# A change to a kernel

A Trainium2 kernel in Tile. Each change is traced through the code before it is run; then its result is given, and at the end why.

## The inputs

From the reference program:

~~~python
D_MODEL = 1024
BATCH = 1
SEQ = 1024
DEPTH = 1
PLE_DIM = 256
CONV_DIM = D_MODEL
CONV_K = 3
RET_HEADS = 8
RET_DK = D_MODEL // 16
RET_DV = 2 * RET_DK
QK_W = RET_HEADS * RET_DK
V_W = RET_HEADS * RET_DV
RET_CHUNK = 128
ROPE_BASE = 10000.0
N_GROUPS = 4
EXPERTS_PER_GROUP = 8
N_EXPERTS = N_GROUPS * EXPERTS_PER_GROUP
TOP_K_IN_GROUP = 2
D_EXPERT = D_MODEL // 2
MOE_BLOCK = 128
EPS = 1e-6
W_IN_WIDTHS = (CONV_DIM, CONV_DIM, CONV_DIM, QK_W, QK_W, V_W, V_W, D_MODEL, D_MODEL)
W_IN_TOTAL = sum(W_IN_WIDTHS)
kernel_name = 'hybrid_conv_retention_hmoe'
_drawn_inputs = setup_inputs
def setup_inputs(seed: int = 0) -> dict:
    key = jax.random.key(seed)
    ks = jax.random.split(key, 24)
    f32 = jnp.float32
    def nrm(k, shape, scale):
        return jax.random.normal(k, shape, f32) * scale
    def gain(k, shape):
        return 1.0 + 0.02 * jax.random.normal(k, shape, f32)
    L = DEPTH
    return {
        'x': nrm(ks[0], (BATCH, SEQ, D_MODEL), 1.0),
        'p': nrm(ks[1], (DEPTH, BATCH, SEQ, PLE_DIM), 1.0),
        'g_mix': gain(ks[2], (L, D_MODEL)),
        'w_in': nrm(ks[3], (L, D_MODEL, W_IN_TOTAL), D_MODEL ** -0.5),
        'conv_w': nrm(ks[4], (L, CONV_K, CONV_DIM), CONV_K ** -0.5),
        'g_ret': gain(ks[5], (L, V_W)),
        'w_out_conv': nrm(ks[6], (L, CONV_DIM, D_MODEL), CONV_DIM ** -0.5),
        'w_out_ret': nrm(ks[7], (L, V_W, D_MODEL), V_W ** -0.5),
        'w_o': nrm(ks[8], (L, D_MODEL, D_MODEL), D_MODEL ** -0.5),
        'g_moe': gain(ks[9], (L, D_MODEL)),
        'w_rg': nrm(ks[10], (L, D_MODEL, N_GROUPS), D_MODEL ** -0.5),
        'b_rg': nrm(ks[11], (L, N_GROUPS), 0.01),
        'w_re': nrm(ks[12], (L, D_MODEL, N_EXPERTS), D_MODEL ** -0.5),
        'b_re': nrm(ks[13], (L, N_EXPERTS), 0.01),
        'w_exp_gate': nrm(ks[14], (L, N_EXPERTS, D_MODEL, D_EXPERT), D_MODEL ** -0.5),
        'w_exp_up': nrm(ks[15], (L, N_EXPERTS, D_MODEL, D_EXPERT), D_MODEL ** -0.5),
        'w_exp_down': nrm(ks[16], (L, N_EXPERTS, D_EXPERT, D_MODEL), D_EXPERT ** -0.5),
        'g_ple_in': gain(ks[17], (L, D_MODEL)),
        'w_ple_gate': nrm(ks[18], (L, D_MODEL, D_MODEL), D_MODEL ** -0.5),
        'w_ple_proj': nrm(ks[19], (L, PLE_DIM, D_MODEL), PLE_DIM ** -0.5),
        'g_ple_post': gain(ks[20], (L, D_MODEL)),
        'g_final': gain(ks[21], (D_MODEL,)),
    }
def setup_inputs(seed=0):
    import zlib
    import numpy as np
    out = dict(_drawn_inputs(seed))
    spreads = {}
    factors = {'g_ret': 4.861,
     'b_rg': 19.622,
     'b_re': 12.433,
     'g_ple_in': 22.902,
     'g_ple_post': 23.034,
     'g_final': 7.538,
     'g_moe': 3.354}
    for name, (base, spread) in spreads.items():
        noise = np.random.default_rng([zlib.crc32(name.encode()), seed]).standard_normal(out[name].shape)
        drawn = base * np.exp(spread * noise) if base else spread * noise
        out[name] = __import__('jax').numpy.asarray(drawn.astype(out[name].dtype))
    for name, factor in factors.items():
        out[name] = (out[name] * factor).astype(out[name].dtype)
    return out
~~~

## The kernel

This version passes the check below. Parts that the changes do not touch are left out, as marked.

~~~python
from contextlib import ExitStack
import numpy as np
import concourse.bass as bass
import concourse.tile as tile
from concourse import mybir
from concourse.bass import ds
from concourse._compat import with_exitstack
F32 = mybir.dt.float32
F32R = mybir.dt.float32r
BF = mybir.dt.bfloat16
I32 = mybir.dt.int32
AF = mybir.ActivationFunctionType
OP = mybir.AluOpType
AX = mybir.AxisListType
PSUM = bass.MemoryType.PSUM
DRAM = bass.MemoryType.DRAM
S, D, NH, DK, DV = 1024, 1024, 8, 64, 128
NG, EG, NE, DE, PD = 4, 8, 32, 512, 256
HT = 512
EPS = 1e-6
OOB = 5000.0
CAP = 96
NX = 24
C_ID, C_TRI, C_ONE, C_IOTA = 0, 128, 256, 384
C_TOK, C_REV4, C_REV8, C_MH, C_IOX, C_KC, C_ALL = 512, 528, 532, 540, 541, 565, 576
C_CAUS, C_QD, C_KD, C_G, C_MIX = 576, 704, 1216, 1224, 1228
C_CS, C_N = 1228, 2252
# ... lines 28 to 41 left out
    lg = np.log1p(-np.exp2(-5.0 - np.arange(NH, dtype=np.float64)))
# ... lines 43 to 56 left out
def tile_kernel(ctx, tc, cst, x, p, g_mix, w_in, conv_w, g_ret, w_out_conv, w_out_ret, w_o, g_moe,
# ... lines 58 to 60 left out
    V, A, P, T, Y = nc.vector, nc.scalar, nc.gpsimd, nc.tensor, nc.sync
# ... lines 62 to 64 left out
    w_ple_gate, w_ple_proj = w_ple_gate[0], w_ple_proj[0]
    w_exp_gate, w_exp_up, w_exp_down = w_exp_gate[0], w_exp_up[0], w_exp_down[0]
    def row_bcast(src, n):
        return bass.AP(tensor=src.tensor, offset=src.offset, ap=[[0, 128], [1, n]])
    cons = ctx.enter_context(tc.tile_pool(name="cons", bufs=1, side="left"))
    big = ctx.enter_context(tc.tile_pool(name="big", bufs=8, side="left"))
    dram = ctx.enter_context(tc.tile_pool(name="dram", bufs=1, space=DRAM))
    wst = ExitStack()
    wp = wst.enter_context(tc.tile_pool(name="wp", bufs=3, side="left", reuse_waits="tile"))
    dst = ExitStack()
    wk = dst.enter_context(tc.tile_pool(name="wk", bufs=2, side="right", reuse_waits="tile"))
    ps = dst.enter_context(tc.tile_pool(name="ps", bufs=1, space=PSUM, reuse_waits="tile"))
    def bt(name, dt=F32R):
        return big.tile([128, 4096], dt, name=name, tag="big", bufs=8)
    def w2k(name, dt=F32):
        return wk.tile([128, 512], dt, name=name, tag="w2k", bufs=7)
    def w4k(name, dt=F32):
        return wk.tile([128, 1024], dt, name=name, tag="w4k", bufs=2)
    def acc(name):
        return ps.tile([128, 512], F32, name=name, tag="acc", bufs=3)
    def trp(name):
        return ps.tile([128, 4, 128], F32, name=name, tag="tr", bufs=1)
    cs = cons.tile([128, C_ALL], F32, name="cs")
    Y.dma_start(out=cs, in_=cst[:, 0:C_ALL])
    cm = wk.tile([128, C_MIX - C_ALL], F32, name="cm", bufs=1)
    Y.dma_start(out=cm, in_=cst[:, C_ALL:C_MIX])
    ident = cs[:, C_ID:C_ID + 128]
# ... lines 92 to 101 left out
    mh = cs[:, C_MH:C_MH + 1]
    iox = cs[:, C_IOX:C_IOX + NX]
    kcap = cs[:, C_KC:C_KC + 10]
    vr = wk.tile([48, 128], F32, name="vr", bufs=1)
    Y.dma_start(out=vr[0:8], in_=g_mix.rearrange("o (a b) -> (o a) b", b=128))
    Y.dma_start(out=vr[8:16], in_=g_ret.rearrange("o (a b) -> (o a) b", b=128))
    Y.dma_start(out=vr[16:40], in_=conv_w[0].rearrange("k (a b) -> (k a) b", b=128))
    Y.dma_start(out=vr[40:48], in_=g_ple_in.rearrange("o (a b) -> (o a) b", b=128))
    vt = cons.tile([128, 48], F32, name="vt")
# ... lines 111 to 114 left out
    wr = cons.tile([128, 8, 36], F32, name="wr")
    Y.dma_start(out=wr[:, :, 0:4], in_=w_rg[0].rearrange("(p k) n -> p k n", k=8))
    Y.dma_start(out=wr[:, :, 4:36], in_=w_re[0].rearrange("(p k) n -> p k n", k=8))
    br = cons.tile([128, 36], F32, name="br")
    Y.dma_start(out=br[:, 0:4], in_=row_bcast(b_rg, 4))
    Y.dma_start(out=br[:, 4:36], in_=row_bcast(b_re, 32))
    state = wk.tile([128, 4, 256], F32, name="state", bufs=1)
    V.memset(state, 0.0)
    carry = wk.tile([128, 8, 2], F32, name="carry", bufs=1)
    V.memset(carry, 0.0)
    rwt = cons.tile([128, 8, 2], F32, name="rwt")
    asg = cons.tile([128, 2, 8, 32], F32, name="asg")
    asum = wk.tile([128, 8, 32], F32, name="asum", bufs=1)
    rank = cons.tile([128, 2, 8], F32, name="rank")
    lst = cons.tile([CAP, 32], F32, name="lst")
    x2d = dram.tile([S, D], F32, name="x2d")
    h2d = dram.tile([S, D], F32, name="h2d")
    yd = dram.tile([2 * S, D], F32, name="yd")
    pled = dram.tile([S, D], F32, name="pled")
    def split(src, hi, lo):
        A.activation(hi, src, AF.Copy)
        V.tensor_tensor(lo, src, hi, op=OP.subtract)
    def mm3(o, lh, ll, rh, rl, start, stop, skip=False):
        T.matmul(o, lh, rh, start=start, stop=False, skip_group_check=skip)
        T.matmul(o, lh, rl, start=False, stop=False, skip_group_check=skip)
        T.matmul(o, ll, rh, start=False, stop=stop, skip_group_check=skip)
    def wchunk(src, k0, nk, c0, nn, name):
        raw = wp.tile([128, 1024], F32, name=name + "r", tag="raw", bufs=2)
        hl = wp.tile([128, 2, 1024], F32R, name=name + "s", tag="hl", bufs=3)
        Y.dma_start(out=raw.rearrange("p (k n) -> p k n", k=nk),
                    in_=src[k0 * 128:(k0 + nk) * 128, c0:c0 + nn].rearrange("(k p) n -> p k n", p=128))
        split(raw, hl[:, 0], hl[:, 1])
        return hl.rearrange("p s (k n) -> p s k n", k=nk)
    def rstd(ss, n, name):
        m = wk.tile([128, 8], F32, name=name, tag="sm", bufs=4)
        w = ss.shape[-1]
        V.tensor_scalar(m[:, :w], ss, 1.0 / n, EPS, op0=OP.mult, op1=OP.add)
        P.tensor_tensor(m[:, :w], m[:, :w], mh.to_broadcast([128, w]), op=OP.pow)
        return m[:, :w]
    def sumsq(src, name, pool=wk):
        s = pool.tile([128, 8], F32, name=name, tag="sm", bufs=4)
        j = pool.tile([128, 1024], BF, name=name + "j", tag="w2k", bufs=7)
        A.activation(j, src, AF.Square, accum_out=s[:, 0:1])
        return s[:, 0:1]
    def norm_T(hf):
        hh, hl_ = bt("hh"), bt("hl")
        hv = hh.rearrange("p (k t) -> p k t", k=8)
        lv = hl_.rearrange("p (k t) -> p k t", k=8)
        for t in range(4):
            xt = w4k("xt")
            Y.dma_start(out=xt, in_=x[(hf * 4 + t) * 128:(hf * 4 + t + 1) * 128])
            rs = rstd(sumsq(xt, "xss"), D, "xrs")
            V.tensor_scalar(xt, xt, rs, None, op0=OP.mult)
            for g in range(2):
                pt = trp("xtp")
                for j in range(4):
                    k = g * 4 + j
                    T.transpose(pt[:, j], xt[:, k * 128:(k + 1) * 128], ident)
                ht = w2k("ht")
                h4 = ht.rearrange("p (a b) -> p a b", a=4)
                V.tensor_tensor(h4, pt, gmix[:, g * 4:g * 4 + 4, None].to_broadcast([128, 4, 128]), op=OP.mult)
                sl = (slice(None), slice(g * 4, g * 4 + 4), slice(t * 128, (t + 1) * 128))
                split(h4, hv[sl], lv[sl])
        return hv, lv
    def fm(o, wc, f, hv, lv):
        for k in range(8):
            mm3(o, wc[:, 0, k, f * 128:(f + 1) * 128], wc[:, 1, k, f * 128:(f + 1) * 128], hv[:, k], lv[:, k],
                k == 0, k == 7)
    def qkv(hf, hv, lv):
        qk = bt("qk", F32).rearrange("p (s t n) -> p s t n", s=2, t=4)
        vv = bt("vv", F32).rearrange("p (t n) -> p t n", t=4)
        rt = wk.tile([128, 4, 2, 64], F32, name="rt", bufs=1)
        Y.dma_start(out=rt.rearrange("p t s d -> p (t s d)"),
                    in_=cst[:, C_CS + hf * 512:C_CS + hf * 512 + 512])
        cosT, sinT = rt[:, :, 0], rt[:, :, 1]
        for cc in range(8):
# ... lines 191 to 227 left out
    def retention(hf, c, qk, vv, oT):
# ... lines 229 to 241 left out
        sm = []
        for par in range(2):
            sp = ps.tile([128, 4, 128], F32, name="sp", tag="S", bufs=2)
# ... lines 245 to 248 left out
            V.tensor_tensor(sb, sp, caus[:, None, :].to_broadcast([128, 4, 128]), op=OP.mult)
            sm.append(sb)
        for b in range(2):
            op = ps.tile([128, 4, 128], F32, name="op", tag="o", bufs=1)
# ... lines 253 to 263 left out
            o_sb = w2k("osb").rearrange("p (a b) -> p a b", a=4)
            A.activation(o_sb, op, AF.Copy)
            sq = w2k("osq").rearrange("p (a b) -> p a b", a=4)
            A.activation(sq, op, AF.Square)
            ss = wk.tile([128, 8], F32, name="oss", tag="sm", bufs=4)
            V.tensor_reduce(ss[:, 0:4], sq, axis=AX.X, op=OP.add)
            rs = rstd(ss[:, 0:4], DV, "ors")
            V.tensor_tensor(o_sb, o_sb, rs[:, :, None].to_broadcast([128, 4, 128]), op=OP.mult)
            pt = trp("otp")
            for j in range(4):
                T.transpose(pt[:, j], o_sb[:, j], ident)
            A.activation(oT[:, 4 * b:4 * b + 4, c * 128:(c + 1) * 128], pt, AF.Copy)
        if last:
            return
        kv = ps.tile([128, 4, 128], F32, name="kv", tag="kv", bufs=1)
# ... lines 279 to 283 left out
        for par in range(2):
            r = slice(par * 64, par * 64 + 64)
            sv = state[r, :, par * 128:par * 128 + 128]
            V.tensor_tensor(sv, sv, kv[r], op=OP.add)
            V.tensor_tensor(sv, sv, Gd[r, :, None].to_broadcast([64, 4, 128]), op=OP.mult)
    def conv_ft(f, wu, wc_, wb, j, hv, lv, zh, zl):
        u = acc("u")
        fm(u, wu, j, hv, lv)
        us = w2k("us")
        A.activation(us, u, AF.Copy)
        c = acc("c")
        fm(c, wc_, j, hv, lv)
        cu = wk.tile([128, 514], F32, name="cu", tag="cu", bufs=2)
        P.tensor_copy(cu[:, 0:2], carry[:, f])
        V.tensor_tensor(cu[:, 2:514], c, us, op=OP.mult)
        P.tensor_copy(carry[:, f], cu[:, 512:514])
        cv = w2k("cv")
        V.tensor_scalar(cv, cu[:, 0:512], cw[:, f:f + 1], None, op0=OP.mult)
        V.scalar_tensor_tensor(cv, cu[:, 1:513], cw[:, 8 + f:9 + f], cv, op0=OP.mult, op1=OP.add)
        V.scalar_tensor_tensor(cv, cu[:, 2:514], cw[:, 16 + f:17 + f], cv, op0=OP.mult, op1=OP.add)
        b = acc("b")
        fm(b, wb, j, hv, lv)
        V.tensor_tensor(cv, b, cv, op=OP.mult)
        split(cv, zh[:, f], zl[:, f])
    def sg_ft(f, ws, hv, lv, oT, rh, rl):
        s = acc("s")
        fm(s, ws, 0, hv, lv)
        sig = w2k("sig")
        A.activation(sig, s, AF.Sigmoid)
        V.scalar_tensor_tensor(sig, s, gret[:, f:f + 1], sig, op0=OP.mult, op1=OP.mult)
        V.tensor_tensor(sig, sig, oT[:, f], op=OP.mult)
        split(sig, rh[:, f], rl[:, f])
    def mix_ft(f, hv, lv, zh, zl, rh, rl, mhv, mlv):
        tt = []
        for mcol, ysrc, ah, al in ((7168, w_out_ret, rh, rl), (6144, w_out_conv, zh, zl)):
# ... lines 319 to 326 left out
        V.tensor_tensor(tt[0], tt[0], tt[1], op=OP.add)
        split(tt[0], mhv[:, f], mlv[:, f])
    def out_proj(hf, mhv, mlv):
        x2 = bt("x2", F32).rearrange("p (t n) -> p t n", t=4)
        Y.dma_start(out=x2, in_=x[hf * 512:(hf + 1) * 512].rearrange("(t p) n -> p t n", p=128))
        for cc in range(4):
            a = [acc("oa"), acc("ob")]
            for kh in range(2):
                wc = wchunk(w_o, kh * 4, 4, cc * 256, 256, "wo")
                for t in range(4):
                    for k in range(4):
                        kk = kh * 4 + k
                        mm3(a[t // 2][:, (t % 2) * 256:(t % 2) * 256 + 256],
                            mhv[:, kk, t * 128:(t + 1) * 128], mlv[:, kk, t * 128:(t + 1) * 128],
                            wc[:, 0, k], wc[:, 1, k], kk == 0 and t % 2 == 0, kk == 7, True)
            for b in range(2):
                sl = x2[:, b * 2:b * 2 + 2, cc * 256:(cc + 1) * 256]
                V.tensor_tensor(sl, a[b].rearrange("p (t n) -> p t n", t=2), sl, op=OP.add)
        return x2
    def router(hf, x2, gm):
        lg = wk.tile([128, 4, 36], F32, name="lg", bufs=1)
        for t in range(4):
            gt = hf * 4 + t
            Y.dma_start(out=x2d[gt * 128:(gt + 1) * 128], in_=x2[:, t])
            rs = rstd(sumsq(x2[:, t], "x2s"), D, "x2r")
            h2 = w4k("h2")
            V.scalar_tensor_tensor(h2, x2[:, t], rs, gm, op0=OP.mult, op1=OP.mult)
            Y.dma_start(out=h2d[gt * 128:(gt + 1) * 128], in_=h2)
            h2v = h2.rearrange("p (a k) -> p k a", k=8)
            hTs = []
            for g in range(2):
                pt = trp("h2p")
                for j in range(4):
                    T.transpose(pt[:, j], h2v[:, g * 4 + j], ident)
                hT = w2k("h2T").rearrange("p (a b) -> p a b", a=4)
                A.activation(hT, pt, AF.Copy)
                hTs.append(hT)
            lp = ps.tile([128, 512], F32, name="lp", tag="kv", bufs=1)
            for k in range(8):
                T.matmul(lp[:, 0:36], hTs[k // 4][:, k % 4], wr[:, k], start=k == 0, stop=k == 7)
            V.tensor_tensor(lg[:, t], lp[:, 0:36], br, op=OP.add)
        def sm(shape, name):
            return wk.tile([128] + shape, F32, name=name, bufs=1)
# ... lines 370 to 372 left out
        V.tensor_reduce(gx, gl, axis=AX.X, op=OP.max)
        dg, g1, t1 = sm([4, 4], "dg"), sm([4, 4], "g1"), sm([4], "t1")
        V.tensor_tensor(dg, gl, gx[:, :, None].to_broadcast([128, 4, 4]), op=OP.subtract)
        V.tensor_scalar(g1, dg, 0.0, None, op0=OP.is_ge)
        V.tensor_tensor(g1, g1, rev4[:, None, :].to_broadcast([128, 4, 4]), op=OP.mult)
        V.tensor_reduce(t1, g1, axis=AX.X, op=OP.max)
        V.tensor_tensor(g1, g1, t1[:, :, None].to_broadcast([128, 4, 4]), op=OP.is_equal)
        el = sm([4, 4, 8], "el")
        V.tensor_tensor(el, lg[:, :, 4:36].rearrange("p t (g e) -> p t g e", g=4),
                        g1[:, :, :, None].to_broadcast([128, 4, 4, 8]), op=OP.mult)
        ei = sm([4, 8], "ei")
# ... lines 384 to 398 left out
        rp = ps.tile([128, 16, 32], F32, name="rp", tag="kv", bufs=1)
        for t in range(4):
            gt = hf * 4 + t
            for u in range(gt + 1):
                T.matmul(rp[:, t], ones if u < gt else tri, asum[:, u], start=u == 0, stop=u == gt)
        rsel = sm([2, 4, 32], "rsel")
        for s in range(2):
            V.tensor_tensor(rsel[:, s], asg[:, s, h4], rp[:, 0:4], op=OP.mult)
        V.tensor_reduce(rank[:, :, h4], rsel, axis=AX.X, op=OP.add)
        lp2 = ps.tile([128, 512], F32, name="lp2", tag="kv", bufs=1)
# ... lines 409 to 424 left out
        V.tensor_reduce(gw, dg, axis=AX.X, op=OP.add)
# ... lines 426 to 428 left out
        V.tensor_scalar(dn, e2, 1.0, None, op0=OP.add)
        V.tensor_tensor(dn, dn, gw, op=OP.mult)
        V.reciprocal(rwt[:, h4, 0], dn)
        V.tensor_tensor(rwt[:, h4, 1], rwt[:, h4, 0], e2, op=OP.mult)
    ple = {}
    def ple_load():
        raw, rows = bt("pr", F32), bt("prow", F32)
        Y.dma_start(out=raw[:, 0:2048].rearrange("p (t n) -> p t n", t=8),
                    in_=p.rearrange("(t p) n -> p t n", p=128))
        Y.dma_start(out=raw[:, 2048:4096].rearrange("p (k n) -> p k n", k=2),
                    in_=w_ple_proj.rearrange("(k p) n -> p k n", p=128))
        Y.dma_start(out=rows[:, 0:1024], in_=row_bcast(g_ple_post, 1024))
        ple.update(raw=raw, rows=rows)
    def ple_rest():
        raw, rows = ple["raw"], ple["rows"]
        hi, lo = bt("ph"), bt("pl")
        split(raw[:, 2048:4096], hi[:, 2048:4096], lo[:, 2048:4096])
        pv = raw[:, 0:2048].rearrange("p (t n) -> p t n", t=8)
        for k in range(2):
            for g in range(2):
                pt = trp("pTp")
                for j in range(4):
                    T.transpose(pt[:, j], pv[:, g * 4 + j, k * 128:(k + 1) * 128], ident)
                c0 = k * 1024 + g * 512
                split(pt.rearrange("p a b -> p (a b)"), hi[:, c0:c0 + 512], lo[:, c0:c0 + 512])
        for t in range(8):
            a = [acc("pa"), acc("pb")]
            s = wk.tile([128, 8], F32, name="pss", tag="sm", bufs=4)
            for b in range(2):
                for k in range(2):
                    l0, r0 = k * 1024 + t * 128, 2048 + k * 1024 + b * 512
                    mm3(a[b], hi[:, l0:l0 + 128], lo[:, l0:l0 + 128], hi[:, r0:r0 + 512], lo[:, r0:r0 + 512],
                        k == 0, k == 1)
                j = w2k("pj", BF)
                A.activation(j[:, 0:512], a[b], AF.Square, accum_out=s[:, b:b + 1])
            V.tensor_tensor(s[:, 2:3], s[:, 0:1], s[:, 1:2], op=OP.add)
            rs = rstd(s[:, 2:3], D, "prs")
            po = w4k("po")
            for b in range(2):
                V.scalar_tensor_tensor(po[:, b * 512:(b + 1) * 512], a[b], rs, rows[:, b * 512:(b + 1) * 512],
                                       op0=OP.mult, op1=OP.mult)
            Y.dma_start(out=pled[t * 128:(t + 1) * 128], in_=po)
    wsrc = {0: (w_exp_gate, 8), 1: (w_exp_up, 8), 2: (w_exp_down, 4)}
    def wview(e, w):
        src, k = wsrc[w]
        return src[e].rearrange("(p k) n -> p (k n)", k=k)
    def prefetch0():
        r = []
        for w in range(2):
            raw = bt("raw0", F32)
            Y.dma_start(out=raw, in_=wview(0, w))
            r.append(raw)
        return r
    hT = norm_T(0)
    late = None
    for hf in range(2):
        hv, lv = hT
        qk, vv = qkv(hf, hv, lv)
        if late is not None:
            router(0, *late)
        oT = bt("oT", F32).rearrange("p (f t) -> p f t", f=8)
        zh, zl = (bt(n).rearrange("p (f t) -> p f t", f=8) for n in ("zh", "zl"))
        for c in range(4):
            retention(hf, c, qk, vv, oT)
            for f in (2 * c, 2 * c + 1):
                wu = wchunk(w_in, 0, 8, f * 128, 128, "wu")
# ... lines 495 to 500 left out
        mhv, mlv = (bt(n).rearrange("p (f t) -> p f t", f=8) for n in ("mh", "ml"))
# ... lines 502 to 505 left out
        gm = w4k("gm")
        Y.dma_start(out=gm, in_=row_bcast(g_moe, 1024))
        x2 = out_proj(hf, mhv, mlv)
        late = (x2, gm)
    ple_load()
    pre = prefetch0()
    router(1, *late)
    ple_rest()
    if 'x2' in dbg:
        for t in range(8):
            xx = w4k("xx")
            Y.dma_start(out=xx, in_=x2d[t * 128:(t + 1) * 128])
            Y.dma_start(out=dbg['x2'][t * 128:(t + 1) * 128], in_=xx)
        Y.dma_start(out=dbg['lst'], in_=lst)
        Y.dma_start(out=dbg['rwt'], in_=rwt)
        Y.dma_start(out=dbg['rank'], in_=rank)
    fl = cons.tile([128, 16], F32, name="fl")
    bid = cons.tile([128, 16], F32, name="bid")
    pos = cons.tile([128, 16], F32, name="pos")
    ebt = cons.tile([128, NX], F32, name="ebt")
    nxi = cons.tile([128, 1], I32, name="nxi")
    def extra_blocks():
        def sm(shape, name):
            t = w2k(name)[0:shape[0], 0:int(np.prod(shape[1:]))]
            return t.rearrange("p (a b) -> p a b", a=shape[1]) if len(shape) == 3 else t
# ... lines 531 to 535 left out
        V.tensor_reduce(fl, cmp_, axis=AX.X, op=OP.add)
        V.scalar_tensor_tensor(pos, fl, -float(CAP), rk, op0=OP.mult, op1=OP.add)
        cp = ps.tile([128, 512], F32, name="xp0", tag="kv", bufs=1)
# ... lines 539 to 545 left out
        V.tensor_reduce(ex, c7, axis=AX.X, op=OP.add)
        sp = ps.tile([128, 512], F32, name="xp1", tag="kv", bufs=1)
# ... lines 548 to 556 left out
        V.tensor_reduce(bid, sel, axis=AX.X, op=OP.add)
        V.tensor_tensor(bid, bid, fl, op=OP.add)
        has = sm([128, 16], "xhas")
        V.tensor_scalar(has, fl, 0.5, None, op0=OP.is_gt)
        V.tensor_tensor(bid, bid, has, op=OP.mult)
        V.tensor_scalar(bid, bid, -1.0, None, op0=OP.add)
        ep = ps.tile([128, 512], F32, name="xp2", tag="kv", bufs=1)
# ... lines 564 to 569 left out
        bp = ps.tile([128, 512], F32, name="xp3", tag="kv", bufs=1)
# ... lines 571 to 578 left out
    mr = mst.enter_context(tc.tile_pool(name="mr", bufs=4, side="left", reuse_waits="tile"))
    mw = mst.enter_context(tc.tile_pool(name="mw", bufs=1, side="right", reuse_waits="tile"))
    mp = mst.enter_context(tc.tile_pool(name="mp", bufs=1, space=PSUM, reuse_waits="tile"))
    fi = mw.tile([CAP, 2, 32], F32, name="fi")
    ii = cons.tile([CAP, 2, 32], I32, name="ii")
    def rows_to_index(src, ga, sc):
        V.tensor_scalar(sc, src, 0.5, OOB + 1.0, op0=OP.is_lt, op1=OP.mult)
        V.scalar_tensor_tensor(sc, src, -1.0, sc, op0=OP.add, op1=OP.add)
        V.tensor_scalar(ga, sc, float(S), -float(S), op0=OP.is_ge, op1=OP.mult)
        V.tensor_tensor(ga, ga, sc, op=OP.add)
# ... lines 589 to 591 left out
    for i in range(2):
        g = mw.tile([CAP, 1024], F32, name=f"xg{i}")
        P.memset(g, 0.0)
        xgs.append(g)
    def gather(e):
        g = xgs[e % 2]
        P.indirect_dma_start(out=g, out_offset=None, in_=h2d,
                             in_offset=bass.IndirectOffsetOnAxis(ap=ii[:, 0, e:e + 1], axis=0),
                             bounds_check=S - 1, oob_is_err=False)
        return g
    def wexp(e, w):
        hi, lo = bt("eh"), bt("el")
        v = wview(e, w)
        for h in range(2):
            sl = slice(h * 2048, h * 2048 + 2048)
            if e == 0 and w < 2:
                split(pre[w][:, sl], hi[:, sl], lo[:, sl])
            else:
                raw = mr.tile([128, 2048], F32, name="mraw", tag="mraw", bufs=4)
# ... lines 611 to 614 left out
    def expert_x(e):
        gv = gather(e).rearrange("t (a k) -> t k a", k=8)
        xh = mw.tile([128, 8, CAP], F32R, name="xh", tag="xh", bufs=2)
        xl = mw.tile([128, 8, CAP], F32R, name="xl", tag="xl", bufs=2)
        for g in range(2):
            pt = mp.tile([128, 4, CAP], F32, name="xp", tag="xp", bufs=2)
            for j in range(4):
                T.transpose(pt[:, j], gv[:, g * 4 + j], ident[0:CAP, 0:CAP])
            split(pt, xh[:, g * 4:g * 4 + 4], xl[:, g * 4:g * 4 + 4])
        return xh, xl
    def expert_in(e, xt):
        xh, xl = xt
        pp = []
        for w in range(2):
            wh, wl = wexp(e, w)
            o = mp.tile([CAP, 512], F32, name="gu"[w], tag="gu"[w], bufs=1)
# ... lines 631 to 633 left out
        sg = mw.tile([CAP, 512], F32, name="sg")
        A.activation(sg, pp[0], AF.Silu)
        hd = mw.tile([CAP, 512], F32, name="hd")
        V.tensor_tensor(hd, pp[1], sg, op=OP.mult)
        return hd
    def expert_hT(hd):
        hv = hd.rearrange("t (a k) -> t k a", k=4)
        pt = mp.tile([128, 4, CAP], F32, name="hp", tag="hp", bufs=1)
        for j in range(4):
            T.transpose(pt[:, j], hv[:, j], ident[0:CAP, 0:CAP])
        th = mw.tile([128, 4, CAP], F32R, name="th")
        tl = mw.tile([128, 4, CAP], F32R, name="tl")
        split(pt, th, tl)
        return th, tl
    def expert_out(e, ht):
        th, tl = ht
        wh, wl = wexp(e, 2)
        yt = mw.tile([CAP, 1024], F32, name="yt", bufs=2)
        for b in range(2):
            o = mp.tile([CAP, 512], F32, name="y", tag="y", bufs=2)
            for k in range(4):
                mm3(o, th[:, k], tl[:, k], wh[:, k, b * 512:(b + 1) * 512], wl[:, k, b * 512:(b + 1) * 512],
                    k == 0, k == 3)
            A.activation(yt[:, b * 512:(b + 1) * 512], o, AF.Copy)
        P.indirect_dma_start(out=yd, out_offset=bass.IndirectOffsetOnAxis(ap=ii[:, 1, e:e + 1], axis=0),
                             in_=yt, in_offset=None, bounds_check=2 * S - 1, oob_is_err=False)
# ... lines 660 to 662 left out
        hd = expert_in(e, xt)
# ... lines 664 to 669 left out
    wg = []
    for c in range(2):
        hi, lo = bt("fh"), bt("fl")
        for h in range(2):
            raw = mr.tile([128, 2048], F32, name="mraw", tag="mraw", bufs=4)
# ... lines 675 to 680 left out
    ctr = cons.tile([128, 1], F32, name="ctr")
    V.memset(ctr, 0.0)
    n_extra = nc.values_load(nxi[0:1, 0:1], min_val=0, max_val=NX - 1)
    with tc.For_i(0, n_extra, 1):
        with tc.tile_pool(name="lw", bufs=1, side="right") as lw, \
                tc.tile_pool(name="lp", bufs=1, space=PSUM) as lp:
            eq = lw.tile([128, NX], F32, name="leq")
            ef = lw.tile([128, 1], F32, name="lef")
            ei = lw.tile([128, 1], I32, name="lei")
# ... lines 690 to 695 left out
            for w in range(3):
                src, k = wsrc[w]
                raw = bt("lraw", F32)
                Y.dma_start(out=raw, in_=src[ds(ev, 1)].rearrange("o (p k) n -> p (o k n)", k=k))
                ws.append(raw.rearrange("p (k n) -> p k n", k=k))
            lp1 = lp.tile([128, 512], F32, name="lps", bufs=1)
            lid = lw.tile([128, 16], F32, name="lid")
# ... lines 703 to 705 left out
            for i in range(16):
                oh1 = lw.tile([128, CAP], F32, name="loh", bufs=2)
                V.tensor_scalar(oh1, iota[:, 0:CAP], pos[:, i:i + 1], None, op0=OP.is_equal)
                T.matmul(lp1[0:CAP, 0:1], oh1, lid[:, i:i + 1], start=i == 0, stop=i == 15)
            ll = lw.tile([CAP, 1], F32, name="ll")
            lf = lw.tile([CAP, 2], F32, name="lf")
            li = lw.tile([CAP, 2], I32, name="li")
# ... lines 713 to 715 left out
            xg = lw.tile([CAP, 1024], F32, name="lxg")
# ... lines 717 to 721 left out
            xt = lw.tile([128, 8, CAP], F32, name="lxt")
            for g in range(2):
                pt = lp.tile([128, 4, CAP], F32, name="lpt", bufs=2)
# ... lines 725 to 728 left out
            for w in range(2):
                o = lp.tile([CAP, 512], F32, name="lg" + "gu"[w], bufs=1)
# ... lines 731 to 733 left out
            hd = lw.tile([CAP, 512], F32, name="lhd")
# ... lines 735 to 737 left out
            pt = lp.tile([128, 4, CAP], F32, name="lpt", bufs=2)
            for j in range(4):
                T.transpose(pt[:, j], hv[:, j], ident[0:CAP, 0:CAP])
            th = lw.tile([128, 4, CAP], F32, name="lth")
            A.activation(th, pt, AF.Copy)
            yt = lw.tile([CAP, 1024], F32, name="lyt")
            for b in range(2):
                o = lp.tile([CAP, 512], F32, name="ly", bufs=1)
# ... lines 746 to 751 left out
    fw = ctx.enter_context(tc.tile_pool(name="fw", bufs=2, side="right", reuse_waits="tile"))
    fp = ctx.enter_context(tc.tile_pool(name="fp", bufs=1, space=PSUM, reuse_waits="tile"))
    gf = fw.tile([128, 1024], F32, name="gf", bufs=1)
    Y.dma_start(out=gf, in_=row_bcast(g_final, 1024))
    def frstd(src, name):
        s = fw.tile([128, 2], F32, name=name, bufs=2)
        j = fw.tile([128, 1024], BF, name=name + "j", bufs=1)
        A.activation(j, src, AF.Square, accum_out=s[:, 0:1])
        V.tensor_scalar(s[:, 0:1], s[:, 0:1], 1.0 / D, EPS, op0=OP.mult, op1=OP.add)
        P.tensor_tensor(s[:, 1:2], s[:, 0:1], mh, op=OP.pow)
        return s[:, 1:2]
    def fin_head(t):
        sl = slice(t * 128, (t + 1) * 128)
        ft = bt("ft", F32).rearrange("p (s n) -> p s n", s=4)
        Y.dma_start(out=ft[:, 0], in_=x2d[sl])
        Y.dma_start(out=ft[:, 3], in_=pled[sl])
        Y.dma_start(out=ft[:, 1], in_=yd[t * 128:(t + 1) * 128])
        Y.dma_start(out=ft[:, 2], in_=yd[S + t * 128:S + (t + 1) * 128])
        for s in range(2):
            V.scalar_tensor_tensor(ft[:, 0], ft[:, 1 + s], rwt[:, t, s:s + 1], ft[:, 0], op0=OP.mult, op1=OP.add)
        rs = frstd(ft[:, 0], "f1")
        V.tensor_scalar(ft[:, 1], ft[:, 0], rs, None, op0=OP.mult)
        th = fw.tile([128, 8, 128], F32R, name="fth")
        tl = fw.tile([128, 8, 128], F32R, name="ftl")
        for g in range(2):
            pt = fp.tile([128, 4, 128], F32, name="fpt", bufs=2)
            for j in range(4):
                k = g * 4 + j
                T.transpose(pt[:, j], ft[:, 1, k * 128:(k + 1) * 128], ident)
            h4 = fw.tile([128, 4, 128], F32, name="fh4")
            V.tensor_tensor(h4, pt, gpin[:, g * 4:g * 4 + 4, None].to_broadcast([128, 4, 128]), op=OP.mult)
            split(h4, th[:, g * 4:g * 4 + 4], tl[:, g * 4:g * 4 + 4])
        return ft, th, tl
    def fin_tail(t, hd):
        ft, th, tl = hd
        for c in range(2):
            o = fp.tile([128, 512], F32, name="fo", bufs=4)
            for k in range(8):
                mm3(o, th[:, k], tl[:, k], wg[c][0][:, k], wg[c][1][:, k], k == 0, k == 7)
            cc = slice(c * 512, (c + 1) * 512)
            A.activation(ft[:, 2, cc], o, AF.Sigmoid)
            V.tensor_tensor(ft[:, 2, cc], ft[:, 2, cc], ft[:, 3, cc], op=OP.mult)
            V.tensor_tensor(ft[:, 0, cc], ft[:, 0, cc], ft[:, 2, cc], op=OP.add)
        rs = frstd(ft[:, 0], "f2")
        V.scalar_tensor_tensor(ft[:, 1], ft[:, 0], rs, gf, op0=OP.mult, op1=OP.mult)
        Y.dma_start(out=out[t * 128:(t + 1) * 128], in_=ft[:, 1])
    hd = fin_head(0)
    for t in range(8):
        nx = fin_head(t + 1) if t < 7 else None
        fin_tail(t, hd)
        hd = nx
_INS = ['x', 'p', 'g_mix', 'w_in', 'conv_w', 'g_ret', 'w_out_conv', 'w_out_ret', 'w_o', 'g_moe', 'w_rg', 'b_rg',
        'w_re', 'b_re', 'w_exp_gate', 'w_exp_up', 'w_exp_down', 'g_ple_in', 'w_ple_gate', 'w_ple_proj',
        'g_ple_post', 'g_final']
def kernel(**inputs):
# ... lines 807 to 810 left out
    args.append(nc.dram_tensor("consts_dram", (128, C_N), F32, kind="ExternalInput").ap())
    for name in _INS:
        a = np.ascontiguousarray(inputs[name])
        arrays[f"in_{name}_dram"] = a
        args.append(nc.dram_tensor(f"in_{name}_dram", a.shape, mybir.dt.from_np(a.dtype),
                                   kind="ExternalInput").ap())
    args.append(nc.dram_tensor("out_0_dram", (1, S, D), F32, kind="ExternalOutput").ap())
# ... lines 818 to 822 left out
~~~

## The check

Each version is built for the chip and then run in the instruction-level simulator with its race detector on. The run must end, and the outputs must be finite and agree with the reference within bounds. A version can fail by a data race, a semaphore race, a deadlock, NaN or inf, wrong values, a read of memory that it has not written, or a refusal by the build. The simulator fills memory that was never written with NaN and refuses most reads of bytes that still belong to an earlier tile. Tile gives a tile its slot at its first write; tiles of one tag take their slots in the order in which the code first writes them, while other ready work may be reordered; a deadlock over slots is found when the kernel is built.

## Change 1, to the kernel above

~~~diff
--- before.py
+++ after.py
@@ -77,7 +77,7 @@
     def bt(name, dt=F32R):
         return big.tile([128, 4096], dt, name=name, tag="big", bufs=8)
     def w2k(name, dt=F32):
-        return wk.tile([128, 512], dt, name=name, tag="w2k", bufs=7)
+        return wk.tile([128, 512], dt, name=name, tag="w2k", bufs=6)
     def w4k(name, dt=F32):
         return wk.tile([128, 1024], dt, name=name, tag="w4k", bufs=2)
     def acc(name):
@@ -130,7 +130,6 @@
     x2d = dram.tile([S, D], F32, name="x2d")
     h2d = dram.tile([S, D], F32, name="h2d")
     yd = dram.tile([2 * S, D], F32, name="yd")
-    pled = dram.tile([S, D], F32, name="pled")
     def split(src, hi, lo):
         A.activation(hi, src, AF.Copy)
         V.tensor_tensor(lo, src, hi, op=OP.subtract)
@@ -153,7 +152,7 @@
         return m[:, :w]
     def sumsq(src, name, pool=wk):
         s = pool.tile([128, 8], F32, name=name, tag="sm", bufs=4)
-        j = pool.tile([128, 1024], BF, name=name + "j", tag="w2k", bufs=7)
+        j = pool.tile([128, 1024], BF, name=name + "j", tag="w2k", bufs=6)
         A.activation(j, src, AF.Square, accum_out=s[:, 0:1])
         return s[:, 0:1]
     def norm_T(hf):
@@ -248,6 +247,7 @@
             sb = w2k("sb").rearrange("p (a b) -> p a b", a=4)
             V.tensor_tensor(sb, sp, caus[:, None, :].to_broadcast([128, 4, 128]), op=OP.mult)
             sm.append(sb)
+        osb = []
         for b in range(2):
             op = ps.tile([128, 4, 128], F32, name="op", tag="o", bufs=1)
             n = 0
@@ -261,7 +261,7 @@
                     T.matmul(op[:, (a_ % 2) * 2:(a_ % 2) * 2 + 2], qt[:, a_],
                              state[:, a_].rearrange("p (u v) -> p u v", u=2), start=False, stop=True,
                              skip_group_check=True)
-            o_sb = w2k("osb").rearrange("p (a b) -> p a b", a=4)
+            o_sb = wk.tile([128, 512], F32, name="osb", bufs=2).rearrange("p (a b) -> p a b", a=4)
             A.activation(o_sb, op, AF.Copy)
             sq = w2k("osq").rearrange("p (a b) -> p a b", a=4)
             A.activation(sq, op, AF.Square)
@@ -269,12 +269,15 @@
             V.tensor_reduce(ss[:, 0:4], sq, axis=AX.X, op=OP.add)
             rs = rstd(ss[:, 0:4], DV, "ors")
             V.tensor_tensor(o_sb, o_sb, rs[:, :, None].to_broadcast([128, 4, 128]), op=OP.mult)
-            pt = trp("otp")
-            for j in range(4):
-                T.transpose(pt[:, j], o_sb[:, j], ident)
-            A.activation(oT[:, 4 * b:4 * b + 4, c * 128:(c + 1) * 128], pt, AF.Copy)
+            osb.append(o_sb)
+        def turn():
+            for b in range(2):
+                pt = trp("otp")
+                for j in range(4):
+                    T.transpose(pt[:, j], osb[b][:, j], ident)
+                A.activation(oT[:, 4 * b:4 * b + 4, c * 128:(c + 1) * 128], pt, AF.Copy)
         if last:
-            return
+            return turn
         kv = ps.tile([128, 4, 128], F32, name="kv", tag="kv", bufs=1)
         for a_ in range(4):
             for par in range(2):
@@ -286,6 +289,7 @@
             sv = state[r, :, par * 128:par * 128 + 128]
             V.tensor_tensor(sv, sv, kv[r], op=OP.add)
             V.tensor_tensor(sv, sv, Gd[r, :, None].to_broadcast([64, 4, 128]), op=OP.mult)
+        return turn
     def conv_ft(f, wu, wc_, wb, j, hv, lv, zh, zl):
         u = acc("u")
         fm(u, wu, j, hv, lv)
@@ -328,6 +332,7 @@
         split(tt[0], mhv[:, f], mlv[:, f])
     def out_proj(hf, mhv, mlv):
         x2 = bt("x2", F32).rearrange("p (t n) -> p t n", t=4)
+        ss = wk.tile([128, 4, 4], F32, name="x2ss", bufs=2)
         Y.dma_start(out=x2, in_=x[hf * 512:(hf + 1) * 512].rearrange("(t p) n -> p t n", p=128))
         for cc in range(4):
             a = [acc("oa"), acc("ob")]
@@ -342,29 +347,38 @@
             for b in range(2):
                 sl = x2[:, b * 2:b * 2 + 2, cc * 256:(cc + 1) * 256]
                 V.tensor_tensor(sl, a[b].rearrange("p (t n) -> p t n", t=2), sl, op=OP.add)
-        return x2
-    def router(hf, x2, gm):
+                for t in (2 * b, 2 * b + 1):
+                    j = wk.tile([128, 256], BF, name="x2j", bufs=1)
+                    A.activation(j, x2[:, t, cc * 256:(cc + 1) * 256], AF.Square, accum_out=ss[:, t, cc:cc + 1])
+            if hf == 1:
+                prefetch(cc)
+        return x2, ss
+    def router(hf, x2, ss, gm):
         lg = wk.tile([128, 4, 36], F32, name="lg", bufs=1)
+        st = wk.tile([128, 8], F32, name="x2t", tag="sm", bufs=4)
+        V.tensor_reduce(st[:, 0:4], ss, axis=AX.X, op=OP.add)
+        rs = rstd(st[:, 0:4], D, "x2r")
+        h2 = bt("h2", F32).rearrange("p (t n) -> p t n", t=4)
+        lp = ps.tile([128, 4, 128], F32, name="lp", tag="kv", bufs=1)
         for t in range(4):
             gt = hf * 4 + t
-            Y.dma_start(out=x2d[gt * 128:(gt + 1) * 128], in_=x2[:, t])
-            rs = rstd(sumsq(x2[:, t], "x2s"), D, "x2r")
-            h2 = w4k("h2")
-            V.scalar_tensor_tensor(h2, x2[:, t], rs, gm, op0=OP.mult, op1=OP.mult)
-            Y.dma_start(out=h2d[gt * 128:(gt + 1) * 128], in_=h2)
-            h2v = h2.rearrange("p (a k) -> p k a", k=8)
-            hTs = []
+            V.scalar_tensor_tensor(h2[:, t], x2[:, t], rs[:, t:t + 1], gm, op0=OP.mult, op1=OP.mult)
+            Y.dma_start(out=h2d[gt * 128:(gt + 1) * 128], in_=h2[:, t])
+            h2v = h2[:, t].rearrange("p (a k) -> p k a", k=8)
             for g in range(2):
-                pt = trp("h2p")
+                pt = trp("h2p") if g == 0 else ps.tile([128, 4, 128], F32, name="h2q", tag="o", bufs=1)
                 for j in range(4):
                     T.transpose(pt[:, j], h2v[:, g * 4 + j], ident)
                 hT = w2k("h2T").rearrange("p (a b) -> p a b", a=4)
-                A.activation(hT, pt, AF.Copy)
-                hTs.append(hT)
-            lp = ps.tile([128, 512], F32, name="lp", tag="kv", bufs=1)
-            for k in range(8):
-                T.matmul(lp[:, 0:36], hTs[k // 4][:, k % 4], wr[:, k], start=k == 0, stop=k == 7)
-            V.tensor_tensor(lg[:, t], lp[:, 0:36], br, op=OP.add)
+                if g == 0:
+                    A.activation(hT, pt, AF.Copy)
+                else:
+                    V.tensor_copy(hT, pt)
+                for j in range(4):
+                    k = g * 4 + j
+                    T.matmul(lp[:, t, 0:36], hT[:, j], wr[:, k], start=k == 0, stop=k == 7)
+        V.tensor_tensor(lg, lp[:, :, 0:36], br[:, None, :].to_broadcast([128, 4, 36]), op=OP.add)
+        Y.dma_start(out=x2d[hf * 512:(hf + 1) * 512].rearrange("(t p) n -> p t n", p=128), in_=x2)
         def sm(shape, name):
             return wk.tile([128] + shape, F32, name=name, bufs=1)
         h4 = slice(hf * 4, hf * 4 + 4)
@@ -377,7 +391,7 @@
         V.tensor_tensor(g1, g1, rev4[:, None, :].to_broadcast([128, 4, 4]), op=OP.mult)
         V.tensor_reduce(t1, g1, axis=AX.X, op=OP.max)
         V.tensor_tensor(g1, g1, t1[:, :, None].to_broadcast([128, 4, 4]), op=OP.is_equal)
-        el = sm([4, 4, 8], "el")
+        el = w2k("el")[:, 0:128].rearrange("p (t g e) -> p t g e", t=4, g=4)
         V.tensor_tensor(el, lg[:, :, 4:36].rearrange("p t (g e) -> p t g e", g=4),
                         g1[:, :, :, None].to_broadcast([128, 4, 4, 8]), op=OP.mult)
         ei = sm([4, 8], "ei")
@@ -401,7 +415,7 @@
             gt = hf * 4 + t
             for u in range(gt + 1):
                 T.matmul(rp[:, t], ones if u < gt else tri, asum[:, u], start=u == 0, stop=u == gt)
-        rsel = sm([2, 4, 32], "rsel")
+        rsel = w2k("rsel")[:, 0:256].rearrange("p (s t e) -> p s t e", s=2, t=4)
         for s in range(2):
             V.tensor_tensor(rsel[:, s], asg[:, s, h4], rp[:, 0:4], op=OP.mult)
         V.tensor_reduce(rank[:, :, h4], rsel, axis=AX.X, op=OP.add)
@@ -430,55 +444,17 @@
         V.tensor_tensor(dn, dn, gw, op=OP.mult)
         V.reciprocal(rwt[:, h4, 0], dn)
         V.tensor_tensor(rwt[:, h4, 1], rwt[:, h4, 0], e2, op=OP.mult)
-    ple = {}
-    def ple_load():
-        raw, rows = bt("pr", F32), bt("prow", F32)
-        Y.dma_start(out=raw[:, 0:2048].rearrange("p (t n) -> p t n", t=8),
-                    in_=p.rearrange("(t p) n -> p t n", p=128))
-        Y.dma_start(out=raw[:, 2048:4096].rearrange("p (k n) -> p k n", k=2),
-                    in_=w_ple_proj.rearrange("(k p) n -> p k n", p=128))
-        Y.dma_start(out=rows[:, 0:1024], in_=row_bcast(g_ple_post, 1024))
-        ple.update(raw=raw, rows=rows)
-    def ple_rest():
-        raw, rows = ple["raw"], ple["rows"]
-        hi, lo = bt("ph"), bt("pl")
-        split(raw[:, 2048:4096], hi[:, 2048:4096], lo[:, 2048:4096])
-        pv = raw[:, 0:2048].rearrange("p (t n) -> p t n", t=8)
-        for k in range(2):
-            for g in range(2):
-                pt = trp("pTp")
-                for j in range(4):
-                    T.transpose(pt[:, j], pv[:, g * 4 + j, k * 128:(k + 1) * 128], ident)
-                c0 = k * 1024 + g * 512
-                split(pt.rearrange("p a b -> p (a b)"), hi[:, c0:c0 + 512], lo[:, c0:c0 + 512])
-        for t in range(8):
-            a = [acc("pa"), acc("pb")]
-            s = wk.tile([128, 8], F32, name="pss", tag="sm", bufs=4)
-            for b in range(2):
-                for k in range(2):
-                    l0, r0 = k * 1024 + t * 128, 2048 + k * 1024 + b * 512
-                    mm3(a[b], hi[:, l0:l0 + 128], lo[:, l0:l0 + 128], hi[:, r0:r0 + 512], lo[:, r0:r0 + 512],
-                        k == 0, k == 1)
-                j = w2k("pj", BF)
-                A.activation(j[:, 0:512], a[b], AF.Square, accum_out=s[:, b:b + 1])
-            V.tensor_tensor(s[:, 2:3], s[:, 0:1], s[:, 1:2], op=OP.add)
-            rs = rstd(s[:, 2:3], D, "prs")
-            po = w4k("po")
-            for b in range(2):
-                V.scalar_tensor_tensor(po[:, b * 512:(b + 1) * 512], a[b], rs, rows[:, b * 512:(b + 1) * 512],
-                                       op0=OP.mult, op1=OP.mult)
-            Y.dma_start(out=pled[t * 128:(t + 1) * 128], in_=po)
     wsrc = {0: (w_exp_gate, 8), 1: (w_exp_up, 8), 2: (w_exp_down, 4)}
     def wview(e, w):
         src, k = wsrc[w]
         return src[e].rearrange("(p k) n -> p (k n)", k=k)
-    def prefetch0():
-        r = []
-        for w in range(2):
-            raw = bt("raw0", F32)
-            Y.dma_start(out=raw, in_=wview(0, w))
-            r.append(raw)
-        return r
+    pre = {}
+    def prefetch(i):
+        e, w = divmod(i, 3)
+        pre[e, w] = bt("raw0", F32)
+        for h in range(2):
+            sl = slice(h * 2048, h * 2048 + 2048)
+            Y.dma_start(out=pre[e, w][:, sl], in_=wview(e, w)[:, sl])
     hT = norm_T(0)
     late = None
     for hf in range(2):
@@ -489,8 +465,10 @@
         oT = bt("oT", F32).rearrange("p (f t) -> p f t", f=8)
         zh, zl = (bt(n).rearrange("p (f t) -> p f t", f=8) for n in ("zh", "zl"))
         for c in range(4):
-            retention(hf, c, qk, vv, oT)
+            turn = retention(hf, c, qk, vv, oT)
             for f in (2 * c, 2 * c + 1):
+                if f % 2:
+                    turn()
                 wu = wchunk(w_in, 0, 8, f * 128, 128, "wu")
                 wcg = wchunk(w_in, 0, 8, 1024 + f * 128, 128, "wc")
                 wb = wchunk(w_in, 0, 8, 2048 + f * 128, 128, "wb")
@@ -505,12 +483,9 @@
             hT = norm_T(1)
         gm = w4k("gm")
         Y.dma_start(out=gm, in_=row_bcast(g_moe, 1024))
-        x2 = out_proj(hf, mhv, mlv)
-        late = (x2, gm)
-    ple_load()
-    pre = prefetch0()
+        x2, ss = out_proj(hf, mhv, mlv)
+        late = (x2, ss, gm)
     router(1, *late)
-    ple_rest()
     if 'x2' in dbg:
         for t in range(8):
             xx = w4k("xx")
@@ -604,8 +579,8 @@
         v = wview(e, w)
         for h in range(2):
             sl = slice(h * 2048, h * 2048 + 2048)
-            if e == 0 and w < 2:
-                split(pre[w][:, sl], hi[:, sl], lo[:, sl])
+            if (e, w) in pre:
+                split(pre[e, w][:, sl], hi[:, sl], lo[:, sl])
             else:
                 raw = mr.tile([128, 2048], F32, name="mraw", tag="mraw", bufs=4)
                 Y.dma_start(out=raw, in_=v[:, sl])
@@ -667,6 +642,19 @@
             expert_out(e - 1, ht)
         ht = expert_hT(hd)
     expert_out(NE - 1, ht)
+    pv = mr.tile([128, 8, 256], F32, name="pv", tag="mraw", bufs=4)
+    Y.dma_start(out=pv, in_=p.rearrange("(t p) n -> p t n", p=128))
+    wv = mr.tile([128, 2048], F32, name="wv", tag="mraw", bufs=4)
+    Y.dma_start(out=wv.rearrange("p (k n) -> p k n", k=2), in_=w_ple_proj.rearrange("(k p) n -> p k n", p=128))
+    wpl, ppl = bt("wpl"), bt("ppl")
+    split(wv, wpl[:, 0:2048], wpl[:, 2048:4096])
+    for k in range(2):
+        for g in range(2):
+            pt = mp.tile([128, 4, 128], F32, name="pTp", tag="pTp", bufs=1)
+            for j in range(4):
+                T.transpose(pt[:, j], pv[:, g * 4 + j, k * 128:(k + 1) * 128], ident)
+            c0 = k * 1024 + g * 512
+            split(pt.rearrange("p a b -> p (a b)"), ppl[:, c0:c0 + 512], ppl[:, 2048 + c0:2048 + c0 + 512])
     wg = []
     for c in range(2):
         hi, lo = bt("fh"), bt("fl")
@@ -752,19 +740,38 @@
     fw = ctx.enter_context(tc.tile_pool(name="fw", bufs=2, side="right", reuse_waits="tile"))
     fp = ctx.enter_context(tc.tile_pool(name="fp", bufs=1, space=PSUM, reuse_waits="tile"))
     gf = fw.tile([128, 1024], F32, name="gf", bufs=1)
-    Y.dma_start(out=gf, in_=row_bcast(g_final, 1024))
+    gp = fw.tile([128, 1024], F32, name="gp", bufs=1)
+    Y.dma_start(out=gp, in_=row_bcast(g_ple_post, 1024))
     def frstd(src, name):
         s = fw.tile([128, 2], F32, name=name, bufs=2)
-        j = fw.tile([128, 1024], BF, name=name + "j", bufs=1)
+        j = fw.tile([128, 1024], BF, name="f1j", bufs=1)
         A.activation(j, src, AF.Square, accum_out=s[:, 0:1])
         V.tensor_scalar(s[:, 0:1], s[:, 0:1], 1.0 / D, EPS, op0=OP.mult, op1=OP.add)
         P.tensor_tensor(s[:, 1:2], s[:, 0:1], mh, op=OP.pow)
         return s[:, 1:2]
+    pls = []
+    def ple(t):
+        if t % 4 == 0:
+            pls.append(bt("ple", F32).rearrange("p (t n) -> p t n", t=4))
+        a = [fp.tile([128, 512], F32, name="pa", bufs=2) for _ in range(2)]
+        s = fw.tile([128, 2], F32, name="pss", bufs=2)
+        for b in range(2):
+            for k in range(2):
+                l0, r0 = k * 1024 + t * 128, k * 1024 + b * 512
+                mm3(a[b], ppl[:, l0:l0 + 128], ppl[:, 2048 + l0:2048 + l0 + 128],
+                    wpl[:, r0:r0 + 512], wpl[:, 2048 + r0:2048 + r0 + 512], k == 0, k == 1)
+            j = fw.tile([128, 1024], BF, name="f1j", bufs=1)
+            A.activation(j[:, 0:512], a[b], AF.Square, accum_out=s[:, b:b + 1])
+        V.tensor_tensor(s[:, 0:1], s[:, 0:1], s[:, 1:2], op=OP.add)
+        V.tensor_scalar(s[:, 0:1], s[:, 0:1], 1.0 / D, EPS, op0=OP.mult, op1=OP.add)
+        P.tensor_tensor(s[:, 1:2], s[:, 0:1], mh, op=OP.pow)
+        for b in range(2):
+            V.scalar_tensor_tensor(pls[-1][:, t % 4, b * 512:(b + 1) * 512], a[b], s[:, 1:2],
+                                   gp[:, b * 512:(b + 1) * 512], op0=OP.mult, op1=OP.mult)
     def fin_head(t):
         sl = slice(t * 128, (t + 1) * 128)
-        ft = bt("ft", F32).rearrange("p (s n) -> p s n", s=4)
+        ft = fw.tile([128, 3, 1024], F32, name="ft", bufs=3)
         Y.dma_start(out=ft[:, 0], in_=x2d[sl])
-        Y.dma_start(out=ft[:, 3], in_=pled[sl])
         Y.dma_start(out=ft[:, 1], in_=yd[t * 128:(t + 1) * 128])
         Y.dma_start(out=ft[:, 2], in_=yd[S + t * 128:S + (t + 1) * 128])
         for s in range(2):
@@ -790,16 +797,19 @@
                 mm3(o, th[:, k], tl[:, k], wg[c][0][:, k], wg[c][1][:, k], k == 0, k == 7)
             cc = slice(c * 512, (c + 1) * 512)
             A.activation(ft[:, 2, cc], o, AF.Sigmoid)
-            V.tensor_tensor(ft[:, 2, cc], ft[:, 2, cc], ft[:, 3, cc], op=OP.mult)
+            V.tensor_tensor(ft[:, 2, cc], ft[:, 2, cc], pls[t // 4][:, t % 4, cc], op=OP.mult)
             V.tensor_tensor(ft[:, 0, cc], ft[:, 0, cc], ft[:, 2, cc], op=OP.add)
         rs = frstd(ft[:, 0], "f2")
         V.scalar_tensor_tensor(ft[:, 1], ft[:, 0], rs, gf, op0=OP.mult, op1=OP.mult)
         Y.dma_start(out=out[t * 128:(t + 1) * 128], in_=ft[:, 1])
     hd = fin_head(0)
+    Y.dma_start(out=gf, in_=row_bcast(g_final, 1024))
+    nx = fin_head(1)
     for t in range(8):
-        nx = fin_head(t + 1) if t < 7 else None
+        ple(t)
+    for t in range(8):
         fin_tail(t, hd)
-        hd = nx
+        hd, nx = nx, (fin_head(t + 2) if t < 6 else None)
 _INS = ['x', 'p', 'g_mix', 'w_in', 'conv_w', 'g_ret', 'w_out_conv', 'w_out_ret', 'w_o', 'g_moe', 'w_rg', 'b_rg',
         'w_re', 'b_re', 'w_exp_gate', 'w_exp_up', 'w_exp_down', 'g_ple_in', 'w_ple_gate', 'w_ple_proj',
         'g_ple_post', 'g_final']
~~~

### Trace

1. Hunks in order.
   - `w2k` and the `sumsq` scratch go from 7 to 6 slots of 2 KiB.
   - `pled` is removed.
   - `retention` puts `o_sb` in a new tag `osb` (2 slots of 2 KiB) and returns `turn`, which holds the transposes and the `oT` writes.
   - `out_proj` adds `x2ss` and `x2j`, and calls `prefetch(cc)` when `hf == 1`.
   - `router` puts `h2` in tag `big`, uses one `lp` bank for four token tiles, adds `h2q` on PSUM tag `o`, and stores `x2` in one DMA. `el` and `rsel` move to `w2k`.
   - The early PLE code goes. `pre` becomes a dict of four tiles.
   - After the experts, `pv`, `wv`, `wpl`, `ppl` and PSUM tag `pTp` appear.
   - The final part gains `gp`, `ple(t)` and `pa`. `ft` moves to `fw` with 3 slots, and heads run two ahead.

2. `w2k` at six slots. In `retention` the printed users were two `sb`, `osb` and `osq`, plus whatever lines 229-241 hold. `osb` leaves the tag, so the simultaneous need falls by one, as do the slots. In `router` the printed users are `hT` (two in flight), then `el`, then `rsel`, all with readers close behind. `extra_blocks` takes all its `sm` tiles from `w2k`: `xhas` and the others. Lines 531-535, 539-545, 548-556 and 564-569 are left out, so whether seven were ever live together cannot be seen. The printed lines show tiles such as `cmp_`, `c7` and `sel` dying at the reduction that reads them. No printed line shows seven live. This remains a residual risk.

3. `turn`. For c=0, `retention` writes `osb` tiles 0 and 1; f=0 runs; at f=1 `turn()` transposes both and writes `oT[:, 0:4, 0:128]` and `oT[:, 4:8, 0:128]`. For c=1 two new `osb` tiles take the slots, whose readers were already issued. At c=3, f=7 runs the last turn. With `hf == 1` the `last` branch also returns `turn`. The list `osb` is local to each call, so the closure holds the right tiles. The `sg_ft` call sites are left out. `oT[:, f]` needs all four chunks, and c=3's chunk is written at f=7, before that iteration's convolution.

4. Sum of squares. `accum_out=ss[:, t, cc:cc+1]` runs over cc 0..3, b 0..1, t = 2b, 2b+1: sixteen columns, each written once, after the `V.tensor_tensor` that finishes that slice of x2. The reduction of `ss` [128,4,4] over X fills `st[:, 0:4]`, and `rstd` takes w=4. `rs[:, t:t+1]` is a [128,1] scalar. Tag `sm` has four slots and nothing printed in `router` takes a later one.

5. One bank for `lp`. Does a `start` of token tile 1 spoil tile 0? The Trainium skill's PSUM page says the first matmul of a group clears the written bits of the whole 2 KiB bank, not the data. In code order t=0 issues k=0..7 complete before t=1's k=0, and finished columns keep their data. If t=1's k=0 were hoisted before t=0's k=4, t=0 would lose its partial sum. All are TensorE writes to one tile in one bank, which Tile keeps in queue order for same-bank pairs. Also, `hT` of (t=1, g=0) is first written after that of (t=0, g=1) in tag order. `rp` already packs four groups in one bank this way. The add reads `lp[:, :, 0:36]` after all of them. The order holds as far as the printed lines reach.

6. `big` slots, eight.
   - Router(0): `hh`, `hl`, `qk`, `vv`, `x2`, `h2` make six once `mh` and `ml` are done.
   - `out_proj(1)`: `mh`, `ml`, `x2` and four `raw0` make seven. In `router(1)`, `h2` makes at most eight.
   - Experts: four prefetched plus `eh`, `el` are six. After the split of (0,0) five remain, and w=1 brings seven. (0,2) and (1,0) are consumed by `(e, w) in pre`, and `wview(0, 2)` is also 4096 wide.

7. `big` in the dynamic loop. `wpl`, `ppl` and four `wg` tiles live across it: six. The body takes three `lraw`, nine in all. Is this a deadlock? The third `lraw` (w=2) needs the slot of the first. The first is last read by the w=0 matmuls, which need `lxt`, coming from `lxg`; none of these needs a `big` slot or the third tile. The third DMA is the only instruction held, and ready work behind it may be scheduled first. A cycle needs a reader of the first to depend on the third, and `for w in range(2)` with its `lgg`/`lgu` outputs does not use it. It closes with a loss of overlap, on the premise that the scheduler lets other Sync DMAs pass.
   After the loop the two `ple` tiles make exactly 6 + 2 = 8.

8. PLE layout. `pv` block g*4+j, half k, goes to column k*1024 + (g*4+j)*128, and `l0 = k*1024 + t*128` reads that; the low part is at +2048. Last trip k=1, t=7: columns 1920..2047. `wv` holds k*1024+n, and `r0 = k*1024 + b*512` agrees. Both halves of `ppl` and `wpl` are fully written. In `pss`, columns 0 and 1 are written by the two accumulations, added, then column 1 is rewritten by the power and read as scalar. PSUM inputs go only to ACT and DVE, each DVE instruction having one.

9. PSUM counts. First phase: acc 3, tr 1, S 2, o 1, kv 1 = 8, unchanged. Experts: xp 2, g 1, u 1, hp 1, y 2, pTp 1 = 8. Final: fpt 2, fo 4, pa 2 = 8. All fit.

10. SBUF, first phase, in bytes.
    - `big` 131072; `wp` 2*4096 + 3*8192 = 32768; `cons` about 6600.
    - `wk` printed: w2k 12288, w4k 8192, osb 4096, cm 2608, rt 2048, state 4096, carry 64, asum 1024, vr 512, cu 4112, sm 128, lg 576, x2j 512, x2ss 128: 40384.
    - Total about 210824 against about 212,800 (about 208 KiB), leaving about 2,000 for the small router tiles.
    
    The printed ones take 16 to 128 bytes each; those on lines 370-372, 384-398 and 409-428 cannot be summed. Net growth is 4096 + 640 - 2048 - 512 - 1024 = +1152. The move of `el` and `rsel` saves 1536. This is tight and not closed by a printed line.

11. SBUF, final phase. `ft` 36864, `fth` and `ftl` 16384, `gf` and `gp` 8192, `fh4` 4096, `f1j` 2048: about 67600. With `big` 131072 and `cons` 6600 it is about 205300, below about 212,800. This needs `mr` closed. It is: `lp` takes six banks in the loop (lps, two lpt, lgg, lgu, ly), so `mp` and the `mst` stack with it must be closed before.

12. Final loop. Heads 0 and 1 hold both `fth` and `ftl` slots. Tail 0 reads head 0, then head 2 takes its slots. At t=5 head 7 is made; at t=6 `hd` becomes head 7 and `nx` None; t=7 ends. `ft` needs at most three slots. `gf` is loaded before tail 0, `gp` before `ple(0)`, and `pls[t // 4][:, t % 4, cc]` is written by `ple(t)` before any tail. `x2d` is written by `router` and `yd` by the expert scatters, as `fin_head` expects.

13. Weighing. No certain fault was found. The riskiest new accesses are the ninth `big` tile in the loop, closed by the independence of the w=0 matmuls from the third `lraw`, and the shared `lp` bank, closed by same-bank queue order. The open ones are first-phase space with about 2 KiB for small tiles, and six `w2k` slots in `extra_blocks`. The forecast is a pass, with refusal for space or a slot deadlock as the alternatives.

Verdict before the run: it passes the check (chance of passing: 72 in 100).

### Result

The version deadlocked.

~~~text
DeadlockException: Deadlock detected!
Tile lraw_13277 (needed by I-13242, BassTileLoopBlock from kernel.py::672) is waiting for a slot of tag 'big' of pool 'big' (bufs=8); only 6 of that tag's slots are held (by fh_13203, fh_13213, fl_13204, fl_13214, ppl_13172, wpl_13171), but this control-flow block can't start until as many are free as its body uses.
If the tiles on a line above must be live at the same time, raise bufs= for their tag or give some of them another tag.
  line 828, in kernel: with tile.TileContext(nc) as tc:
~~~

## Trying a fix

The message says that the loop block needs tag `big` of 8 slots while 6 are held, by `wpl`, `ppl` and two pairs of `fh` and `fl`. The body takes three more, because `raw = bt("lraw", F32)` runs for w = 0, 1, 2. That makes nine. The block starts only when as many slots are free as its body uses, so release of the first `lraw` inside the body cannot help. Before the change only the four `fh`/`fl` tiles crossed the loop: 4 + 3 = 7. The line `wpl, ppl = bt("wpl"), bt("ppl")` set it off. A repair must free one slot at entry, lower the body's need by one, or add a slot. A ninth slot would cost 16384 bytes in every phase. Putting one `lraw` in `lw`, which exists only in the loop, keeps the changed PLE order and costs space only there.

~~~diff
--- before.py
+++ after.py
@@ -684,5 +684,5 @@
             for w in range(3):
                 src, k = wsrc[w]
-                raw = bt("lraw", F32)
+                raw = bt("lraw", F32) if w < 2 else lw.tile([128, 4096], F32, name="lraw2", bufs=1)
                 Y.dma_start(out=raw, in_=src[ds(ev, 1)].rearrange("o (p k) n -> p (o k n)", k=k))
                 ws.append(raw.rearrange("p (k n) -> p k n", k=k))
~~~

The body now takes two `big` slots, and 6 + 2 = 8 lets the block start. The two later `ple` tiles fill the same number. `lw` grows by 16384 bytes to about 34 KiB, beside 131072 for `big` and about 6600 for `cons`, with `mr` and `mw` very likely closed by then. That leaves ample room. The remaining risk is a fault behind the loop, chiefly space or slot order in `fw`, in whose phase the printed total is about 205300 bytes. Chance of passing: 83 in 100.

The patched version passed the check.

The run confirms that two `big` slots in the body fit beside the six held, and that `lw` has room for `lraw2`; the patched version was not run on a chip. The patch cures the fault and keeps the whole change, at 16384 bytes during the loop. The forecast's "about 34 KiB" for `lw` counts more than is printed: its printed tiles come to 15804 bytes, 32188 with `lraw2`, so the rest guesses at left-out lines.

## Why change 1 failed

The deciding rule is that of the control-flow block: Tile schedules a `tc.For_i` as one unit, so the slots its body takes from an outer tag must all be free before it starts. The message applies that rule to this loop. The tiles held across it have readers after it, in `ple(t)` and `fin_tail`, which here depend on the loop (through `yd`, and through the order of first writes in tag `big`, where `ple` follows `lraw`), so none can be released to let it begin, and the wait has no end. Before the change the early PLE code read its `big` tiles before the experts, and its result crossed the loop in `pled`, in DRAM. That left one slot of `big` to spare at the loop.

On a chip. The build stops while the instructions are being ordered, so no program exists and nothing reaches a chip.

The trace in hindsight. Step 7 went wrong. It counted correctly, "six", then "nine in all", and dismissed the count: the third `lraw` could reuse the first's slot, "on the premise that the scheduler lets other Sync DMAs pass". That treats the body as instructions scheduled one by one against the outer slots. The rule that Tile schedules such a block as one unit was not weighed. Step 13 repeated the false closure.

Step 6 counted only phases that stand before the loop, the experts included. Its count of at most eight in `router(1)` is consistent with the patched version passing.

Step 10 left first-phase space open. The patched version keeps that phase and builds, so no shortage exists there. The same run clears the six `w2k` slots, left open in steps 2 and 13. Step 11 summed the final phase only; the loop-phase pool `lw`, where the repair adds 16 KiB, was not totalled.

To carry over. When a change keeps more tiles of a tag live across a `tc.For_i`, add the tiles held across the loop that its body does not use to the slots of that tag that the body uses, and require the sum to fit `bufs`. Reuse among the body's own tiles, argued from instruction order, did not lower that demand here.
